# A change to a kernel

A Trainium2 kernel in Tile. Each change is traced through the code before it is run; then its result is given, and at the end why.

## The inputs

From the reference program:

~~~python
D_MODEL = 1024
BATCH = 1
SEQ = 512
DEPTH = 2
HEAD_DIM = 64
DIL_PAIRS = ((128, 1), (512, 4), (2048, 16))
N_DIL_GROUPS = len(DIL_PAIRS)
DIL_HEADS_PER_GROUP = 4
DIL_HEADS = N_DIL_GROUPS * DIL_HEADS_PER_GROUP
SB_HEADS = 4
DIL_WIDTH = DIL_HEADS * HEAD_DIM
SB_WIDTH = SB_HEADS * HEAD_DIM
DIL_OUT_WIDTH = DIL_HEADS_PER_GROUP * HEAD_DIM
N_BRANCHES = 2
IN_COLS = 3 * DIL_WIDTH + 3 * SB_WIDTH + N_BRANCHES * D_MODEL
D_FF = 2816
CONV_WIDTH = 3
ROPE_THETA = 500000.0
ROPE_DIM = HEAD_DIM // 4
Q_BLOCK = 128
NORM_EPS = 1e-5
MAX_POS_OFFSET = 4096
MASK_VALUE = -1e30
kernel_name = "hybrid_dilated_stickbreaking_convffn"
_drawn_inputs = setup_inputs
def setup_inputs(seed: int = 0) -> dict:
    key = jax.random.key(seed)
    ks = jax.random.split(key, 16)
    f32 = jnp.float32
    nrm = lambda k, shape, s: jax.random.normal(k, shape, f32) * s
    x = jax.random.normal(ks[0], (BATCH, SEQ, D_MODEL), f32)
    offset = jax.random.randint(ks[1], (BATCH, 1), 0, MAX_POS_OFFSET, dtype=jnp.int32)
    positions = offset + jnp.arange(SEQ, dtype=jnp.int32)[None, :]
    return {
        "x": x,
        "positions": positions,
        "norm_mix": 1.0 + nrm(ks[2], (DEPTH, D_MODEL), 0.05),
        "w_in": nrm(ks[3], (DEPTH, D_MODEL, IN_COLS), D_MODEL ** -0.5),
        "b_gate": nrm(ks[4], (DEPTH, N_BRANCHES * D_MODEL), 0.1),
        "w_proj_a": nrm(ks[5], (DEPTH, DIL_OUT_WIDTH, D_MODEL), DIL_OUT_WIDTH ** -0.5),
        "w_proj_b": nrm(ks[6], (DEPTH, SB_WIDTH, D_MODEL), SB_WIDTH ** -0.5),
        "w_out": nrm(ks[7], (DEPTH, D_MODEL, D_MODEL), D_MODEL ** -0.5),
        "norm_ffn": 1.0 + nrm(ks[8], (DEPTH, D_MODEL), 0.05),
        "w_up": nrm(ks[9], (DEPTH, D_MODEL, 2 * D_FF), D_MODEL ** -0.5),
        "conv_w": nrm(ks[10], (DEPTH, CONV_WIDTH, D_FF), CONV_WIDTH ** -0.5),
        "conv_b": nrm(ks[11], (DEPTH, D_FF), 0.02),
        "w_down": nrm(ks[12], (DEPTH, D_FF, D_MODEL), D_FF ** -0.5),
        "norm_final": 1.0 + nrm(ks[13], (D_MODEL,), 0.05),
    }
def setup_inputs(seed=0):
    import zlib
    import numpy as np
    out = dict(_drawn_inputs(seed))
    spreads = {}
    factors = {'b_gate': 2.758, 'conv_b': 4.159}
    for name, (base, spread) in spreads.items():
        noise = np.random.default_rng([zlib.crc32(name.encode()), seed]).standard_normal(out[name].shape)
        drawn = base * np.exp(spread * noise) if base else spread * noise
        out[name] = __import__('jax').numpy.asarray(drawn.astype(out[name].dtype))
    for name, factor in factors.items():
        out[name] = (out[name] * factor).astype(out[name].dtype)
    return out
~~~

## The kernel

This version passes the check below.

~~~python
import math
from contextlib import ExitStack
import numpy as np
import concourse.bass as bass
import concourse.tile as tile
from concourse import mybir
from concourse._compat import with_exitstack
F32 = mybir.dt.float32
F32R = mybir.dt.float32r
BF16 = mybir.dt.bfloat16
I32 = mybir.dt.int32
AF = mybir.ActivationFunctionType
ALU = mybir.AluOpType
AX = mybir.AxisListType
PSUM = bass.MemoryType.PSUM
L = 2
T = 512
D = 1024
KD = 8
FF = 2816
MF = 22
EPS = 1e-5
NEG = -1e30
GROUPS = (4, 4, 4, 4, 3, 3)
ND = 2
V_CHUNKS = (6, 7, 8, 11)
NRING = 20
NG = 16
NB = 28
H = (slice(0, 256), slice(256, 512))
NV = 120
MAGIC = 12582912.0
PI_LO = 3.1415925
C_ID, C_M0, C_M2, C_TRI, C_STR, C_INV, C_SGN = 0, 128, 384, 512, 640, 768, 769
C_N = 770
SHUF = [(i + 8) if i < 8 else (i - 8) if i < 16 else i for i in range(32)]
def ffn_order():
    out, prev, g0 = [], None, 0
    for n in GROUPS:
        for i in range(n):
            out.append(("up", g0, n, g0 + i))
            if prev:
                out += [("dn", *prev, c) for c in range(4 * i // n, 4 * (i + 1) // n)]
        prev, g0 = (g0, n), g0 + n
    return out + [("dn", *prev, c) for c in range(2)]
def weight_plan():
    plan = []
    c256 = lambda c: [(256 * c, 256 * c + 256)]
    for c in (9, 10, 11, 0, 3, 6, 1, 4, 7, 2, 5, 8):
        plan.append(("in", range(KD), c256(c)))
    for mp in range(4):
        plan.append(("in", range(KD), c256(12 + mp)))
        plan.append(("in", range(KD), c256(16 + mp)))
        plan.append(("p", range(4), c256(mp)))
    for c in range(4):
        plan.append(("out", range(KD), c256(c)))
    for what, g0, n, c in ffn_order():
        if what == "up":
            plan.append(("up", range(KD), [(128 * c, 128 * c + 128), (FF + 128 * c, FF + 128 * c + 128)]))
        elif g0 + n < MF:
            plan.append(("dn", range(g0, g0 + n), c256(c)))
        else:
            plan.append(("dn", range(g0, g0 + n), [(512 * c, 512 * c + 512)]))
    return plan
def plan_cols(p):
    return len(p[1]) * sum(b - a for a, b in p[2])
def shape_constants():
    c = np.zeros((128, C_N), np.float32)
    p = np.arange(128)[:, None]
    f = np.arange(128)[None, :]
    c[:, C_ID:C_ID + 128] = p == f
    c[:, C_M0:C_M0 + 128] = np.where(f >= p, 0.0, NEG)
    c[:, C_M0 + 128:C_M0 + 256] = np.where(f <= p, 0.0, NEG)
    c[:, C_M2:C_M2 + 128] = np.where((f <= p) & (p % 4 == f % 4), 0.0, NEG)
    c[:, C_TRI:C_TRI + 128] = np.where(p >= f, -1.0, 0.0)
    c[:, C_STR:C_STR + 128] = np.where(p < f, 0.0, NEG)
    inv = [float.fromhex(h) for h in ("0x1.0p+0", "0x1.8d275ep-3", "0x1.34119p-5", "0x1.ddee9cp-8",
                                      "0x1.72ba44p-10", "0x1.1f91fp-12", "0x1.be2188p-15", "0x1.5a0f4ep-17")]
    for r in range(128):
        d = r % 64
        if d < 16:
            c[r, C_INV] = inv[d % 8]
            c[r, C_SGN] = -1.0 if d < 8 else 1.0
    return c
@with_exitstack
def trunk(ctx: ExitStack, tc: tile.TileContext, xt_d, pos_d, cst_d, vec_d, w_d, out_d):
    nc = tc.nc
    V, S, G, PE = nc.vector, nc.scalar, nc.gpsimd, nc.tensor
    one = ctx.enter_context(tc.tile_pool(name="one", bufs=1))
    wp = ctx.enter_context(tc.tile_pool(name="wp", bufs=3))
    sp = ctx.enter_context(tc.tile_pool(name="sp", bufs=1))
    tp = ctx.enter_context(tc.tile_pool(name="tp", bufs=2))
    pa = ctx.enter_context(tc.tile_pool(name="pa", bufs=3, space=PSUM))
    pt = ctx.enter_context(tc.tile_pool(name="pt", bufs=5, space=PSUM))
    cnt = [0]
    def nm(s):
        cnt[0] += 1
        return f"{s}_{cnt[0]}"
    def slot(name, dt=F32):
        return sp.tile([128, 512], dt, tag="g", name=nm(name), bufs=NG)
    def bslot(name, dt=F32):
        return sp.tile([128, 512], dt, tag="b", name=nm(name), bufs=NB)
    def bslot_r(name):
        return bslot(name, F32R)
    def scratch(name, dt=F32):
        return temp(name, dt, bufs=4, tag="S")
    def temp(name, dt=F32, bufs=None, shape=(128, 512), tag=None):
        return tp.tile(list(shape), dt, tag=tag or name, name=nm(name), bufs=bufs)
    def acc():
        return pa.tile([128, 512], F32, tag="acc", name=nm("acc"))
    def att(name):
        return pt.tile([128, 512], F32, tag="att", name=nm(name))
    cst = one.tile([128, C_N], F32, name="cst")
    vec = one.tile([128, L * NV + 8], F32, name="vec")
    xa = one.tile([128, KD, T], F32, name="xa")
    x = [xa[:, k] for k in range(KD)]
    nc.scalar.dma_start(vec, vec_d)
    nc.sync.dma_start(xa[:, 0:2], xt_d[:, 0:2])
    ident = cst[:, C_ID:C_ID + 128]
    ones = one.tile([128, 128], F32, name="ones")
    V.memset(ones, 1.0)
    eps_t = one.tile([128, 1], F32, name="eps_t")
    V.memset(eps_t, EPS)
    half_pi = one.tile([128, 1], F32, name="half_pi")
    V.memset(half_pi, math.pi / 2)
    Ct = one.tile([128, T], F32, name="Ct")
    St = one.tile([128, T], F32, name="St")
    def rope_tables():
        pos = temp("t0", I32, tag="ta")
        nc.sync.dma_start(pos, bass.AP(tensor=pos_d.tensor, offset=pos_d.offset, ap=[[0, 128], [1, T]]))
        ang = temp("t1", tag="tb")
        V.tensor_copy(ang, pos)
        V.tensor_scalar(ang, ang, cst[:, C_INV:C_INV + 1], None, op0=ALU.mult)
        kf = temp("t2", tag="ta")
        V.tensor_scalar(kf, ang, 1.0 / (2 * math.pi), MAGIC, op0=ALU.mult, op1=ALU.add)
        V.tensor_scalar(kf, kf, -MAGIC, None, op0=ALU.add)
        c1 = 6.28125
        c2 = float(np.float32(np.round((2 * math.pi - c1) * 2.0 ** 20) / 2.0 ** 20))
        c3 = 2 * math.pi - c1 - c2
        for c in (c1, c2, c3):
            V.scalar_tensor_tensor(ang, kf, -c, ang, op0=ALU.mult, op1=ALU.add)
        V.tensor_scalar(ang, ang, PI_LO, -PI_LO, op0=ALU.min, op1=ALU.max)
        S.activation(St, ang, AF.Sin)
        V.tensor_scalar(St, St, cst[:, C_SGN:C_SGN + 1], None, op0=ALU.mult)
        ab = temp("t3", tag="ta")
        S.activation(ab, ang, AF.Abs)
        return preload(S.activation(Ct, ab, AF.Sin, bias=half_pi, scale=-1.0))
    def nat(ap):
        return ap.rearrange("p (i r) -> p r i", r=4)
    def per(ap):
        return ap.rearrange("p (r i) -> p r i", r=4)
    def norm_split(k, gcol, st):
        h, lo = bslot_r("xh"), bslot_r("xl")
        g = vec[:, gcol + k:gcol + k + 1]
        S.activation(h, x[k], AF.Copy, scale=g)
        V.scalar_tensor_tensor(lo, x[k], g, h.bitcast(F32), op0=ALU.mult, op1=ALU.subtract)
        st["x", k] = (h, lo)
    def slot_r(name):
        return slot(name, F32R)
    def sq_sum(k, st):
        i = k % 2
        if k < 2:
            st[i] = scratch("sqa")
            S.activation(st[i], x[k], AF.Square)
        else:
            q = temp("sq", tag="ta")
            S.activation(q, x[k], AF.Square)
            (V if i else G).tensor_tensor(st[i], st[i], q, ALU.add)
    LNEXP = "natural_log_exp_and_others"
    def preload(after):
        with tc.issue_after(after.ins):
            return S.preload_act_table_set(LNEXP)
    def r_cols(blocks, pre):
        n = len(blocks)
        ps = att("ss")
        for c, b in enumerate(blocks):
            PE.matmul(ps[:, c:c + 1], b, ones[:, 0:1], start=True, stop=True)
        v, y, t = (temp(w, shape=(128, 8))[:, :n] for w in ("nv", "ny", "nt"))
        V.tensor_scalar(v, ps[:, :n], 1.0 / D, EPS, op0=ALU.mult, op1=ALU.add)
        with tc.issue_after(pre.ins):
            S.activation(y, v, AF.Ln)
        S.activation(y, y, AF.Exp, scale=-0.5)
        V.tensor_tensor(t, y, y, ALU.mult)
        V.tensor_tensor(t, t, v, ALU.mult)
        V.tensor_scalar(t, t, -0.5, 1.5, op0=ALU.mult, op1=ALU.add)
        V.tensor_tensor(y, y, t, ALU.mult)
        return y
    def r_rows(y, n):
        rp = att("rb")
        for b in range(n):
            PE.transpose(rp[:, 128 * b:128 * b + 128], y[:, b:b + 1].to_broadcast([128, 128]), ident)
        return rp
    def rsq(st, pre, perm):
        a = st[0]
        V.tensor_tensor(a, a, st[1], ALU.add)
        blocks = [a[:, b * 128:(b + 1) * 128] for b in range(4)]
        if perm:
            blocks += [nat(a)[:, b] for b in range(4)]
        y = r_cols(blocks, pre)
        r = one.tile([128, T], F32, tag="rbc", name=nm("rbc"), bufs=1)
        S.activation(r, r_rows(y, 4), AF.Copy)
        return r, y
    wpos = [0]
    plan = weight_plan()
    offs = np.cumsum([0] + [plan_cols(p) for p in plan])
    def wraw():
        l, i = divmod(wpos[0], len(plan))
        wpos[0] += 1
        n, nk = plan_cols(plan[i]), len(plan[i][1])
        raw = wp.tile([128, 2048], F32, tag="raw", name=nm("raw"), bufs=2)
        for c in range(0, n, 1024 if wpos[0] == 1 else 2048):
            e = min(n, c + (1024 if wpos[0] == 1 else 2048))
            nc.sync.dma_start(raw[:, c:e], w_d[l, :, int(offs[i]) + c:int(offs[i]) + e])
        return raw, n, nk, plan[i][0]
    def wsplit(src, n=512):
        hi = wp.tile([128, 512], F32R, tag="w", name=nm("hi"), bufs=NRING)
        lo = wp.tile([128, 512], F32R, tag="w", name=nm("lo"), bufs=NRING)
        S.activation(hi[:, :n], src, AF.Copy)
        V.tensor_tensor(lo[:, :n], src, hi[:, :n].bitcast(F32), ALU.subtract)
        return hi, lo
    def wchunk(what, raw=None):
        raw, n, nk, name = raw or wraw()
        assert name == what
        parts = [wsplit(raw[:, c:min(n, c + 512)], min(n, c + 512) - c) for c in range(0, n, 512)]
        def get(m, k):
            i = m * nk + k
            return [t[:, i % 4 * 128:i % 4 * 128 + 128] for t in parts[i // 4]]
        get.rows = lambda k: [t[:, k % 2 * 256:k % 2 * 256 + 256] for t in parts[k // 2]]
        return get
    def proj(ps, w, xs, m, k0=0, cols=slice(0, T)):
        n = len(xs)
        ps = ps[:, cols]
        for k in range(n):
            h, lo = xs[k][0][:, cols], xs[k][1][:, cols]
            a, b = w(m, k0 + k)
            PE.matmul(ps, a, h, start=k == 0, stop=False)
            PE.matmul(ps, a, lo, start=False, stop=False)
            PE.matmul(ps, b, h, start=False, stop=k == n - 1)
    def split(src, mk, name):
        h, lo = mk(name + "h"), mk(name + "l")
        S.activation(h, src, AF.Copy)
        V.tensor_tensor(lo, src, h.bitcast(F32), ALU.subtract)
        return h, lo
    def vproj(w, xs, rt, perm):
        vv = []
        for half in range(2):
            ps = acc().rearrange("p (b c) -> p b c", b=2)
            vt = bslot("v").rearrange("p (b c) -> p b c", b=2)
            for b2 in range(2):
                b = 2 * half + b2
                def tk(t):
                    if perm:
                        return nat(t)[:, b]
                    return t[:, b * 128:(b + 1) * 128]
                for k in range(KD):
                    h, lo = tk(xs[k][0]), tk(xs[k][1])
                    a, b_ = w.rows(k)
                    PE.matmul(ps[:, b2], h, a, start=k == 0, stop=False)
                    PE.matmul(ps[:, b2], lo, a, start=False, stop=False)
                    PE.matmul(ps[:, b2], h, b_, start=False, stop=k == KD - 1)
                S.activation(vt[:, b2], ps[:, b2], AF.Copy, scale=rt[:, b:b + 1])
            vv += [vt[:, 0], vt[:, 1]]
        return vv
    def rope_evac(ps, rC, rS, perm):
        t1 = temp("t0", tag="ta")
        V.tensor_tensor(t1, ps, rC, ALU.mult)
        t2 = temp("t1", tag="tb")
        V.stream_shuffle(t2, ps, SHUF)
        V.tensor_tensor(t2, t2, rS, ALU.mult)
        o = bslot("qk")
        if perm:
            V.tensor_tensor(per(o), nat(t1), nat(t2), ALU.add)
        else:
            V.tensor_tensor(o, t1, t2, ALU.add)
        return o
    def bc(ap, n):
        return ap[:, None, :].to_broadcast([128, n, ap.shape[1]])
    def dil_unit(q, k, vv, u, kbs, mask, mst, dst, num):
        nb = len(kbs)
        W = nb * 128
        nps = att("num").rearrange("p (n t) -> p n t", n=4)
        pTs = []
        pss = [att("qk") for _ in range(2)]
        for pr in range(2):
            for j in range(2):
                r0 = 64 * j
                PE.matmul(pss[j][:, pr * W:(pr + 1) * W], q[pr][r0:r0 + 64, u * 128:(u + 1) * 128],
                          k[pr][r0:r0 + 64, kbs[0] * 128:kbs[0] * 128 + W], start=True, stop=True)
        for j in range(2):
            sc = scratch("sc")
            scv = sc[:, :2 * W].rearrange("p (h w) -> p h w", h=2)
            V.scalar_tensor_tensor(scv, pss[j][:, :2 * W].rearrange("p (h w) -> p h w", h=2), 0.125, bc(mask, 2),
                                   op0=ALU.mult, op1=ALU.add)
            V.tensor_reduce(mst[:, u, j::2], scv, AX.X, ALU.max)
            ng = temp("ng", shape=(128, 2))
            V.tensor_scalar(ng, mst[:, u, j::2], -1.0, None, op0=ALU.mult)
            ptp = att("pt").rearrange("p (n t) -> p n t", n=4)
            for i in range(2):
                S.activation(scv[:, i], scv[:, i], AF.Exp, bias=ng[:, i:i + 1],
                             accum_out=dst[:, u, 2 * i + j:2 * i + j + 1])
                for b in range(nb):
                    PE.transpose(ptp[:, i * nb + b], scv[:, i, b * 128:(b + 1) * 128], ident)
            pT = temp("pT", shape=(128, 514), bufs=3, tag="au")[:, 0:512].rearrange("p (n t) -> p n t", n=4)
            S.activation(pT[:, :2 * nb], ptp[:, :2 * nb], AF.Copy)
            pTs.append(pT)
        for pr in range(2):
            for b in range(nb):
                for j in range(2):
                    h = 2 * pr + j
                    PE.matmul(nps[64 * j:64 * j + 64, pr], vv[kbs[b]][:, h * 64:(h + 1) * 64], pTs[j][:, pr * nb + b],
                              start=b == 0, stop=b == nb - 1, skip_group_check=True)
        for pr in range(2):
            S.activation(num[pr][:, u * 128:(u + 1) * 128], nps[:, pr], AF.Copy)
    def sb_head(q, k, h):
        r0, pr = 64 * (h % 2), h // 2
        zs, hs, ls = [], [], []
        for i in range(4):
            n = T - 128 * i
            z = att("z")[:, :n]
            PE.matmul(z, k[pr][r0:r0 + 64, i * 128:(i + 1) * 128], q[pr][r0:r0 + 64, i * 128:], start=True,
                      stop=False, skip_group_check=True)
            PE.matmul(z[:, :128], id_b, str_b, start=False, stop=False, skip_group_check=True)
            e = temp("t0", tag="ta")[:, :n]
            S.activation(e, z, AF.Abs)
            S.activation(e, e, AF.Exp, scale=-1.0)
            S.activation(e, e, AF.Ln, bias=1.0)
            s = temp("t1", tag="tb")[:, :n]
            V.scalar_tensor_tensor(s, z, 0.0, e, op0=ALU.max, op1=ALU.add)
            if i < 3:
                fh, fl = slot_r("sh"), slot_r("sl")
            o = 256 if i == 3 else 0
            sh, sl = fh[:, o:o + n], fl[:, o:o + n]
            S.activation(sh, s, AF.Copy)
            V.tensor_tensor(sl, s, sh.bitcast(F32), ALU.subtract)
            zs.append(z), hs.append(sh), ls.append(sl)
        A = []
        for i in (3, 2, 1, 0):
            z = zs[i]
            PE.matmul(z, tri, hs[i], start=False, stop=False, skip_group_check=True)
            PE.matmul(z, tri, ls[i], start=False, stop=i == 3, skip_group_check=True)
            for j in range(i + 1, 4):
                o = z[:, 128 * (j - i):]
                PE.matmul(o, neg1, hs[j], start=False, stop=False, skip_group_check=True)
                PE.matmul(o, neg1, ls[j], start=False, stop=j == 3, skip_group_check=True)
            if i != 2:
                fa = slot("A")
            o = 256 if i == 3 else 0
            a = fa[:, o:o + T - 128 * i]
            S.activation(a, z, AF.Exp)
            A.insert(0, a)
        return A
    def sb_pair(q, k, vv, pr):
        As = [sb_head(q, k, 2 * pr + j) for j in range(2)]
        ps = att("pv")
        for i in range(4):
            for j in range(2):
                h = 2 * pr + j
                PE.matmul(ps[64 * j:64 * j + 64, i * 128:], vv[i][:, h * 64:(h + 1) * 64], As[j][i],
                          start=i == 0, stop=i == 3, skip_group_check=True)
        return split(ps, slot_r, "yb")
    vcol = lambda l: l * NV
    st = {}
    first = wraw()
    for k in range(2, KD, 2):
        nc.sync.dma_start(xa[:, k:k + 2], xt_d[:, k:k + 2])
    nc.sync.dma_start(cst, cst_d)
    for k in range(KD):
        norm_split(k, vcol(0), st)
        sq_sum(k, st)
    pre = S.preload_act_table_set(LNEXP)
    tri = one.tile([128, 128], F32R, name="tri")
    V.tensor_copy(tri, cst[:, C_TRI:C_TRI + 128])
    neg1 = one.tile([128, 128], F32R, name="neg1")
    V.tensor_scalar(neg1, ones, -1.0, None, op0=ALU.mult)
    id_b = one.tile([128, 128], BF16, name="id_b")
    V.tensor_copy(id_b, ident)
    str_b = one.tile([128, 128], BF16, name="str_b")
    V.tensor_copy(str_b, cst[:, C_STR:C_STR + 128])
    def final_out(j, sqs, pre):
        a = sqs[:, 0]
        V.tensor_tensor(a, a, sqs[:, 1], ALU.add)
        rp = r_rows(r_cols([a[:, 0:128], a[:, 128:256]], pre), 2)
        g = L * NV
        for k0 in range(0, KD, 2):
            o = slot("o").rearrange("p (k t) -> p k t", k=2)
            for k in range(2):
                V.scalar_tensor_tensor(o[:, k], x[k0 + k][:, H[j]], vec[:, g + k0 + k:g + k0 + k + 1], rp[:, 0:256],
                                       op0=ALU.mult, op1=ALU.mult)
            (nc.sync if k0 % 4 else nc.scalar).dma_start(out_d[:, k0:k0 + 2, H[j]], o)
    for l in range(L):
        b0 = vcol(l)
        c_ffn, c_bg, c_cw, c_cb = b0 + 8, b0 + 16, b0 + 32, b0 + 98
        xs = [st["x", k] for k in range(KD)]
        r, rt = rsq(st, pre, True)
        def sb_qk(sc):
            nonlocal first
            w = wchunk("in", first)
            first = None
            o = []
            for m in range(2):
                ps = acc()
                proj(ps, w, xs, m)
                t = bslot("sbq")
                V.scalar_tensor_tensor(t, ps, sc, r, op0=ALU.mult, op1=ALU.mult)
                o.append(t)
            return o
        q = sb_qk(0.125)
        kk = sb_qk(1.0)
        vv = vproj(wchunk("in"), xs, rt[:, 0:4], False)
        if l == 0:
            rope_tables()
        rC = one.tile([128, T], F32, tag="rC", name=nm("rC"))
        rS = one.tile([128, T], F32, tag="rS", name=nm("rS"))
        V.tensor_tensor(rC, r, Ct, ALU.mult)
        V.tensor_tensor(rS, r, St, ALU.mult)
        yb = [sb_pair(q, kk, vv, pr) for pr in range(2)]
        mst, dst, num = [], [], []
        for g in range(3):
            mst.append(temp(f"mst{g}", shape=(128, 4, 4)))
            dst.append(temp(f"dst{g}", shape=(128, 4, 4)))
            perm = g > 0
            qk = []
            for _ in range(2):
                w = wchunk("in")
                o = []
                for m in range(2):
                    ps = acc()
                    proj(ps, w, xs, m)
                    o.append(rope_evac(ps, rC, rS, perm))
                qk.append(o)
            vv = vproj(wchunk("in"), xs, rt[:, 4:8] if perm else rt[:, 0:4], perm)
            num.append([slot("num") for _ in range(2)])
            tri_m = cst[:, C_M0 + 128:C_M0 + 256]
            for u in range(4):
                if g:
                    kbs, mk = (u,), cst[:, C_M2:C_M2 + 128] if g == 2 else tri_m
                else:
                    kbs, mk = ((u - 1, u), cst[:, C_M0:C_M0 + 256]) if u else ((0,), tri_m)
                dil_unit(qk[0], qk[1], vv, u, kbs, mk, mst[g], dst[g], num[g])
        ml = temp("ml", shape=(128, 3, 2, 16))
        for g in range(3):
            dflat, mflat = dst[g].rearrange("p a b -> p (a b)"), mst[g].rearrange("p a b -> p (a b)")
            ld = temp("ld", shape=(128, 16))
            S.activation(ld, dflat, AF.Ln)
            V.tensor_copy(ml[:, g, 0], mflat)
            V.tensor_tensor(ml[:, g, 1], mflat, ld, ALU.add)
        m0 = temp("m0", shape=(128, 4, 2, 4))
        for j in range(2):
            V.tensor_copy(m0[:, :, j], ml[:, 0, j].rearrange("p (b h) -> p b h", b=4))
        ps = att("tr0")
        for b in range(4):
            PE.transpose(ps[0:8, b * 128:(b + 1) * 128], m0[:, b].rearrange("p a b -> p (a b)"), ident)
        rows = scratch("rows")
        V.tensor_copy(per(rows[0:8]), nat(ps[0:8]))
        ps = att("tr1")
        for u in range(4):
            PE.transpose(ps[:, u * 8:(u + 1) * 8], rows[0:8, u * 128:(u + 1) * 128], ident[0:8, 0:8])
        for j in range(2):
            V.tensor_copy(ml[:, 0, j].rearrange("p (b h) -> p b h", b=4),
                          ps[:, :32].rearrange("p (b j h) -> p b j h", b=4, j=2)[:, :, j])
        mx = temp("mx", shape=(128, 16))
        V.tensor_tensor(mx, ml[:, 0, 1], ml[:, 1, 1], ALU.max)
        V.tensor_tensor(mx, mx, ml[:, 2, 1], ALU.max)
        ex = temp("ex", shape=(128, 3, 2, 16))
        mxb = mx[:, None, :].to_broadcast([128, 6, 16])
        V.tensor_tensor(ex.rearrange("p g j n -> p (g j) n"), ml.rearrange("p g j n -> p (g j) n"), mxb, ALU.subtract)
        last_exp = S.activation(ex, ex, AF.Exp)
        sm = temp("sm", shape=(128, 16))
        V.tensor_tensor(sm, ex[:, 0, 1], ex[:, 1, 1], ALU.add)
        V.tensor_tensor(sm, sm, ex[:, 2, 1], ALU.add)
        V.reciprocal(sm, sm)
        uu = []
        for g in range(3):
            uu.append([])
            for pr in range(2):
                e = scratch("uu")
                def v4(a):
                    return a.rearrange("p (u h) -> p u h", h=4)[:, :, 2 * pr:2 * pr + 2][:, :, :, None].to_broadcast(
                        [128, 4, 2, 64])
                V.tensor_tensor(e.rearrange("p (u h c) -> p u h c", u=4, h=2), v4(ex[:, g, 0]), v4(sm), ALU.mult)
                uu[g].append(e)
        ya = []
        for pr in range(2):
            a = temp("ya", tag="s1")
            for g in (1, 2, 0):
                ps = att("ub")
                for u in range(4):
                    PE.transpose(ps[:, u * 128:(u + 1) * 128], uu[g][pr][:, u * 128:(u + 1) * 128], ident)
                n = num[g][pr]
                if g == 1:
                    V.tensor_tensor(a, ps, n, ALU.mult)
                else:
                    t = temp("t0", tag="ta")
                    if g == 2:
                        V.tensor_tensor(t, ps, n, ALU.mult)
                        V.tensor_tensor(a, a, t, ALU.add)
                    else:
                        V.tensor_tensor(per(t), per(ps), nat(n), ALU.mult)
                        b_ = temp("t1", tag="tb")
                        V.tensor_tensor(nat(b_), per(a), per(t), ALU.add)
            ya.append(split(b_, slot_r, "ya"))
        mixed = []
        for mp in range(4):
            gt = []
            for br in range(2):
                w = wchunk("in")
                for j in range(2):
                    ps = acc()
                    proj(ps, w, xs, j)
                    t = slot("gp")
                    V.tensor_tensor(t, ps, r, ALU.mult)
                    c = c_bg + 8 * br + 2 * mp + j
                    with tc.issue_after(last_exp.ins):
                        last_act = S.activation(t, t, AF.Sigmoid, bias=vec[:, c:c + 1])
                    gt.append(t)
            w = wchunk("p")
            for j in range(2):
                for br, y in enumerate((ya, yb)):
                    ps = att("yp")
                    proj(ps, w, y, j, k0=2 * br)
                    V.tensor_tensor(gt[2 * br + j], ps, gt[2 * br + j], ALU.mult)
                V.tensor_tensor(gt[j], gt[j], gt[2 + j], ALU.add)
                mixed.append(split(gt[j], bslot_r if len(mixed) < 6 else slot_r, "mx"))
        st = {}
        pre = preload(last_act)
        for m in range(KD):
            if m % 2 == 0:
                w = wchunk("out")
            ps = acc()
            proj(ps, w, mixed, m % 2)
            V.tensor_tensor(x[m], ps, x[m], ALU.add)
            norm_split(m, c_ffn, st)
            sq_sum(m, st)
        xs = [st["x", k] for k in range(KD)]
        r, _ = rsq(st, pre, False)
        BT = {}
        def b_ops():
            for n in ("11", "2", "1", "3", "21", "22", "4"):
                for kp in range(2):
                    BT[n, kp] = (bslot_r("Bh"), bslot_r("Bl"))
            for k in range(4):
                hs = []
                for kk in (k, k + 4):
                    h = scratch("h")
                    g = vec[:, c_ffn + kk:c_ffn + kk + 1]
                    V.scalar_tensor_tensor(h, x[kk], g, r, op0=ALU.mult, op1=ALU.mult)
                    hs.append(h)
                b11, b12, b21, b22 = hs[0][:, H[0]], hs[0][:, H[1]], hs[1][:, H[0]], hs[1][:, H[1]]
                t, u = temp("T", tag="s1"), scratch("T")
                t1, t2, t3, t4 = t[:, H[0]], t[:, H[1]], u[:, H[0]], u[:, H[1]]
                G.tensor_tensor(t1, b12, b11, ALU.subtract)
                G.tensor_tensor(t2, b22, t1, ALU.subtract)
                G.tensor_tensor(t3, b22, b12, ALU.subtract)
                G.tensor_tensor(t4, b21, t2, ALU.subtract)
                for n, src in (("11", b11), ("2", t2), ("1", t1), ("3", t3), ("21", b21), ("22", b22), ("4", t4)):
                    hi, lo = (a[:, 256 * (k % 2):256 * (k % 2) + 256] for a in BT[n, k // 2])
                    S.activation(hi, src, AF.Copy)
                    V.tensor_tensor(lo, src, hi.bitcast(F32), ALU.subtract)
        def sprod(ps, w, n, start):
            a, b = w
            for k in range(4):
                hi, lo = (t[:, 256 * (k % 2):256 * (k % 2) + 256] for t in BT[n, k // 2])
                c = slice(128 * k, 128 * k + 128)
                PE.matmul(ps, a[:, c], hi, start=start and k == 0, stop=False, skip_group_check=True)
                PE.matmul(ps, a[:, c], lo, start=False, stop=False, skip_group_check=True)
                PE.matmul(ps, b[:, c], hi, start=False, stop=k == 3, skip_group_check=True)
        def strassen(raw, au, bt):
            a11, a12, a21, a22 = (raw[:, 512 * i:512 * i + 512] for i in range(4))
            X, Y, Z, W = (p[:, 0:256] for p in (acc(), att("Y"), acc(), att("V")))
            S1, S2 = scratch("S"), scratch("S")
            G.tensor_tensor(S1, a21, a22, ALU.add)
            V.tensor_tensor(S2, S1, a11, ALU.subtract)
            sprod(X, wsplit(a11), "11", True)
            s1 = temp("s1")
            p1, U2 = s1[:, H[0]], s1[:, H[1]]
            S.activation(p1, X, AF.Copy)
            sprod(Y, wsplit(S2), "2", True)
            V.tensor_tensor(U2, Y, p1, ALU.add)
            sprod(Z, wsplit(S1), "1", True)
            t5 = p1
            V.tensor_tensor(t5, Z, U2, ALU.add)
            G.tensor_tensor(a21, a11, a21, ALU.subtract)
            sprod(W, wsplit(a21), "3", True)
            V.tensor_tensor(bt[:, H[1]], W, t5, ALU.add)
            sprod(X, wsplit(a12), "21", False)
            S.activation(au[:, 2:258], X, AF.Copy)
            G.tensor_tensor(a11, a12, S2, ALU.subtract)
            sprod(Z, wsplit(a11), "22", False)
            V.tensor_tensor(au[:, 258:514], Z, U2, ALU.add)
            sprod(W, wsplit(a22), "4", False)
            V.tensor_tensor(bt[:, H[0]], W, U2, ALU.add)
        def up(m):
            if m == ND:
                b_ops()
            au = temp("au", shape=(128, 514), bufs=3)
            G.memset(au[:, 0:2], 0.0)
            cw = [vec[:, c_cw + 22 * j + m:c_cw + 22 * j + m + 1] for j in range(3)]
            cv, gt = temp("cv", tag="ta"), temp("gt", tag="tb")
            if m < ND:
                w = wchunk("up")
                pa_, pb_ = acc(), acc()
                proj(pa_, w, xs, 0)
                proj(pb_, w, xs, 1)
                V.tensor_tensor(au[:, 2:514], pa_, r, ALU.mult)
                V.tensor_tensor(gt, pb_, r, ALU.mult)
            else:
                raw = wraw()
                assert raw[3] == "up"
                strassen(raw[0], au, gt)
            S.activation(cv, au[:, 2:514], AF.Identity, scale=cw[2], bias=vec[:, c_cb + m:c_cb + m + 1])
            V.scalar_tensor_tensor(cv, au[:, 1:513], cw[1], cv, op0=ALU.mult, op1=ALU.add)
            V.scalar_tensor_tensor(cv, au[:, 0:512], cw[0], cv, op0=ALU.mult, op1=ALU.add)
            last = S.activation(cv, cv, AF.Silu)
            V.tensor_tensor(gt, gt, cv, ALU.mult)
            gs[m] = split(gt, slot_r, "g")
            return last
        st, gs = {}, {}
        for what, g0, n, c in ffn_order():
            if what == "up":
                last_act = up(c)
                continue
            ys = [gs[m] for m in range(g0, g0 + n)]
            if g0 + n < MF:
                w = wchunk("dn")
                for j in range(2):
                    m = 2 * c + j
                    ps = att("dn")
                    proj(ps, w, ys, j)
                    V.tensor_tensor(x[m], ps, x[m], ALU.add)
                continue
            if c == 0:
                pre = preload(last_act)
                ws = []
            ws.append(wchunk("dn"))
            if l + 1 < L:
                for m in range(4 * c, 4 * c + 4):
                    ps = att("dn")
                    proj(ps, ws[c], ys, m % 4)
                    V.tensor_tensor(x[m], ps, x[m], ALU.add)
                    norm_split(m, vcol(l + 1), st)
                    sq_sum(m, st)
            elif c == 1:
                for j in range(2):
                    sqs = scratch("sqa").rearrange("p (i t) -> p i t", i=2)
                    for m in range(KD):
                        ps = att("dn")
                        proj(ps, ws[m // 4], ys, m % 4, cols=H[j])
                        V.tensor_tensor(x[m][:, H[j]], ps[:, H[j]], x[m][:, H[j]], ALU.add)
                        i = m % 2
                        if m < 2:
                            S.activation(sqs[:, i], x[m][:, H[j]], AF.Square)
                        else:
                            q = temp("sq", tag="ta")[:, 0:256]
                            S.activation(q, x[m][:, H[j]], AF.Square)
                            (V if i else G).tensor_tensor(sqs[:, i], sqs[:, i], q, ALU.add)
                    final_out(j, sqs, pre)
def kernel(x, positions, norm_mix, w_in, b_gate, w_proj_a, w_proj_b, w_out, norm_ffn, w_up, conv_w, conv_b, w_down,
           norm_final):
    import concourse.bacc as _bacc
    import concourse.tile as _tile
    from concourse import mybir as _mybir
    from concourse.bass_utils import run_bass_kernel_spmd as _run
    A = np.asarray
    con = np.ascontiguousarray
    cols = lambda a: A(a).reshape(-1, 128).T
    vec = np.concatenate(
        [b for l in range(L) for b in (cols(A(norm_mix)[l]), cols(A(norm_ffn)[l]), cols(A(b_gate)[l]),
                                       cols(A(conv_w)[l]), cols(A(conv_b)[l]))] + [cols(norm_final)], axis=1)
    mats = {"in": A(w_in), "p": np.concatenate([A(w_proj_a), A(w_proj_b)], axis=1), "out": A(w_out), "up": A(w_up),
            "dn": A(w_down)}
    def chunk(name, ks, rng):
        w = mats[name].reshape(L, -1, 128, mats[name].shape[2])[:, ks.start:ks.stop]
        w = np.concatenate([w[..., a:b] for a, b in rng], axis=3)
        if name == "in" and rng[0][0] // 256 in V_CHUNKS:
            return w.transpose(0, 2, 1, 3).reshape(L, 128, -1)
        w = w.reshape(L, len(ks), 128, -1, 128)
        return w.transpose(0, 2, 3, 1, 4).reshape(L, 128, -1)
    arrays = {
        "xt": con(A(x).reshape(T, KD, 128).transpose(2, 1, 0)),
        "pos": con(A(positions).reshape(1, T)),
        "cst": shape_constants(),
        "vec": con(vec),
        "w": con(np.concatenate([chunk(*p) for p in weight_plan()], axis=2)),
    }
    nc = _bacc.Bacc("TRN2", target_bir_lowering=False, num_devices=1)
    args = [nc.dram_tensor(f"in_{n}_dram", a.shape, _mybir.dt.from_np(a.dtype), kind="ExternalInput").ap()
            for n, a in arrays.items()]
    out = nc.dram_tensor("out_0_dram", (128, KD, T), F32, kind="ExternalOutput").ap()
    with _tile.TileContext(nc) as tc:
        trunk(tc, *args, out)
    r = _run(nc, [{f"in_{n}_dram": a for n, a in arrays.items()}], core_ids=[0])
    return con(r.results[0]["out_0_dram"].transpose(2, 1, 0)).reshape(1, T, D)
~~~

## The check

Each version is built for the chip and then run in the instruction-level simulator with its race detector on. The run must end, and the outputs must be finite and agree with the reference within bounds. A version can fail by a data race, a semaphore race, a deadlock, NaN or inf, wrong values, a read of memory that it has not written, or a refusal by the build. The simulator fills memory that was never written with NaN and refuses most reads of bytes that still belong to an earlier tile. Tile gives a tile its slot at its first write; tiles of one tag take their slots in the order in which the code first writes them, while other ready work may be reordered; a deadlock over slots is found when the kernel is built.

## Change 1, to the kernel above

~~~diff
--- before.py
+++ after.py
@@ -22,7 +22,7 @@
 EPS = 1e-5
 NEG = -1e30
 GROUPS = (4, 4, 4, 4, 3, 3)
-ND = 2
+ND = 3
 V_CHUNKS = (6, 7, 8, 11)
 NRING = 20
 NG = 16
@@ -158,14 +158,13 @@
     def slot_r(name):
         return slot(name, F32R)
     def sq_sum(k, st):
-        i = k % 2
-        if k < 2:
-            st[i] = scratch("sqa")
-            S.activation(st[i], x[k], AF.Square)
+        if k == 0:
+            st["a"] = scratch("sqa")
+            S.activation(st["a"], x[k], AF.Square)
         else:
             q = temp("sq", tag="ta")
             S.activation(q, x[k], AF.Square)
-            (V if i else G).tensor_tensor(st[i], st[i], q, ALU.add)
+            G.tensor_tensor(st["a"], st["a"], q, ALU.add)
     LNEXP = "natural_log_exp_and_others"
     def preload(after):
         with tc.issue_after(after.ins):
@@ -191,8 +190,7 @@
             PE.transpose(rp[:, 128 * b:128 * b + 128], y[:, b:b + 1].to_broadcast([128, 128]), ident)
         return rp
     def rsq(st, pre, perm):
-        a = st[0]
-        V.tensor_tensor(a, a, st[1], ALU.add)
+        a = st["a"]
         blocks = [a[:, b * 128:(b + 1) * 128] for b in range(4)]
         if perm:
             blocks += [nat(a)[:, b] for b in range(4)]
@@ -538,24 +536,27 @@
             for n in ("11", "2", "1", "3", "21", "22", "4"):
                 for kp in range(2):
                     BT[n, kp] = (bslot_r("Bh"), bslot_r("Bl"))
+            hs = []
+            for k in range(KD):
+                h = slot("h")
+                V.scalar_tensor_tensor(h, x[k], vec[:, c_ffn + k:c_ffn + k + 1], r, op0=ALU.mult, op1=ALU.mult)
+                hs.append(h)
+            t = [slot("T") for _ in range(4)]
+            u = [slot("T") for _ in range(4)]
+            src = {}
             for k in range(4):
-                hs = []
-                for kk in (k, k + 4):
-                    h = scratch("h")
-                    g = vec[:, c_ffn + kk:c_ffn + kk + 1]
-                    V.scalar_tensor_tensor(h, x[kk], g, r, op0=ALU.mult, op1=ALU.mult)
-                    hs.append(h)
-                b11, b12, b21, b22 = hs[0][:, H[0]], hs[0][:, H[1]], hs[1][:, H[0]], hs[1][:, H[1]]
-                t, u = temp("T", tag="s1"), scratch("T")
-                t1, t2, t3, t4 = t[:, H[0]], t[:, H[1]], u[:, H[0]], u[:, H[1]]
-                G.tensor_tensor(t1, b12, b11, ALU.subtract)
-                G.tensor_tensor(t2, b22, t1, ALU.subtract)
-                G.tensor_tensor(t3, b22, b12, ALU.subtract)
-                G.tensor_tensor(t4, b21, t2, ALU.subtract)
-                for n, src in (("11", b11), ("2", t2), ("1", t1), ("3", t3), ("21", b21), ("22", b22), ("4", t4)):
-                    hi, lo = (a[:, 256 * (k % 2):256 * (k % 2) + 256] for a in BT[n, k // 2])
-                    S.activation(hi, src, AF.Copy)
-                    V.tensor_tensor(lo, src, hi.bitcast(F32), ALU.subtract)
+                b11, b12, b21, b22 = hs[k][:, H[0]], hs[k][:, H[1]], hs[k + 4][:, H[0]], hs[k + 4][:, H[1]]
+                src[k] = {"11": b11, "12": b12, "21": b21, "22": b22, "1": t[k][:, H[0]], "2": t[k][:, H[1]],
+                          "3": u[k][:, H[0]], "4": u[k][:, H[1]]}
+            for n, a, b, eng in (("11",) * 3 + (None,), ("1", "12", "11", G), ("2", "22", "1", G), ("3", "22", "12", G),
+                                 ("21",) * 3 + (None,), ("22",) * 3 + (None,), ("4", "21", "2", G)):
+                for k in range(4):
+                    sk = src[k]
+                    if eng:
+                        eng.tensor_tensor(sk[n], sk[a], sk[b], ALU.subtract)
+                    hi, lo = (q[:, 256 * (k % 2):256 * (k % 2) + 256] for q in BT[n, k // 2])
+                    S.activation(hi, sk[n], AF.Copy)
+                    V.tensor_tensor(lo, sk[n], hi.bitcast(F32), ALU.subtract)
         def sprod(ps, w, n, start):
             a, b = w
             for k in range(4):
~~~

### Trace

1. Diff, in order.
 - `ND` 2 to 3: `up(2)` becomes a direct product, and `b_ops()` runs at m == 3.
 - `sq_sum`: one accumulator `st["a"]` (tag `S`) in place of `st[0]`, `st[1]`; every add is on `G`.
 - `rsq`: reads `st["a"]`, and the joining add is gone.
 - `b_ops`: eight `h` tiles, four `t` and four `u`, all from `slot(...)`, tag `g`, bufs 16. The old code used `scratch` (tag `S`, 4 bufs) and `temp(..., tag="s1")`. The loop nest is now operand name outside, k inside.

2. `ND` and the weight stream. `up(m)` for m = 2 takes `w = wchunk("up")`. The plan entry is eight k-blocks by 256 columns, 2048 columns, four `wsplit` parts. `get(m, k)` uses i = m*8+k, so m=0 reads parts 0 and 1, and m=1 reads parts 2 and 3. The same chunk is 2048 columns for `strassen`, so `offs` is unchanged. The direct path reads `xs`, which is `st["x", k]` captured before `st, gs = {}, {}`. Is `xs` still held at m = 2? `BT` tiles take tag `b` only when first written, in `b_ops()` at m = 3, and the `up(2)` reads come earlier in the code. This closes.

3. Tag `b` at m = 3. `BT` has 7 names * 2 kp * 2 tiles = 28, equal to `NB`. The `xs` tiles are 16; their last reader is `up(2)`. The first six `mixed` splits (12 tiles) were last read in the `out` projection. No earlier `b` tile needs anything from `b_ops`, so 28 slots can come free. The first writes now run "11" kp 0, "11" kp 1, "2".. in the loop's own order ("11", "1", "2", ...); allocation follows first writes, so the `tile()` order does not matter.

4. `sq_sum` chain. k=0 writes `st["a"]` by `S.activation`. k=1..7 write `q` (tag `ta`, two bufs) and add on `G`. `G` touches SBUF only, so the rule that GpSimd has no PSUM port is kept. `rsq` feeds `a` to PE matmuls after the seventh add; the dependence is on the same tile, so a semaphore orders it. Key `"a"` cannot clash with `("x", k)`. In the layer change, `st` is rebuilt by `{}` before `norm_split` and `sq_sum` fill it again. Are `st[0]` or `st[1]` read elsewhere? The last-layer tail uses its own `sqs`, and `final_out` adds `sqs[:, 0]` and `sqs[:, 1]`. No stale reader remains. The sum order differs only by rounding.

5. `b_ops` arithmetic. For k = 0: `src[0]["1"]` = b12 - b11, `"2"` = b22 - "1", `"3"` = b22 - b12, `"4"` = b21 - "2". These are the old t1, t2, t3, t4. Each tuple has four fields; `("11",) * 3 + (None,)` gives n, a, b, eng. "2" comes after "1", and "4" after "2". The `hi, lo` slice is 256*(k%2) of `BT[n, k // 2]`, which matches `sprod`. Values are right if the code can run.

6. Tag `g`, live tiles when `b_ops()` begins. `up(m)` ends with `gs[m] = split(gt, slot_r, "g")`, two `g` tiles each. At m = 3, `gs[0]`, `gs[1]` and `gs[2]` exist: 6 tiles. Who reads them? `ffn_order()` with `GROUPS[0] = 4` gives up 0, up 1, up 2, up 3, up 4, and then dn (0, 4, c = 0). All eight column outputs of dn (0, 4) read all of `gs[0..3]`. Their last reads are therefore after up(3). Six of the 16 slots are held. The `gp`, `ya`, `yb` and last `mixed` tiles have finished readers by then, so 10 slots can be had.

7. First writes of tag `g` inside `b_ops`. The `h` loop writes eight tiles, hs[0]..hs[7]: 6 + 8 = 14 held. The "11" pass only reads hs[0..3]. The "1" pass on `G` writes t[0]: 15, then t[1]: 16. k = 2 writes t[2], which needs a 17th slot. Which of the 16 can be released?
 - hs[0..3]: the "3" pass reads `b12`, `eng.tensor_tensor(sk["3"], sk["22"], sk["12"])`.
 - hs[4..7]: the "3" pass reads `b22`; "21", "22" and "4" read them too.
 - t[0], t[1]: read by the "2" pass and by "4", which takes "2" from `t`.
 - gs[0..2]: the dn reads.

8. Could reordering open one? hs[0] is held by "3" at k = 0, which is the first write of u[0], also tag `g`. Tiles of one tag are first written in code order, so u[0] comes after t[2] and t[3]. hs[4] has the same reader. t[0] needs "4" at k = 0, which writes the second half of u[0]. So no `h` or `t` tile can be freed before t[2] has its slot.

9. Could the `gs` tiles go first? dn (0, 4, c) multiplies `ys[3]` = `gs[3]`, whose `split` first-writes two `g` tiles after u[3] in code order. `gs[3]` also comes from `strassen`, which reads `BT["4", kp]`, made from "4", made from `t` and `u`. Running only the k = 0..2 matmuls early does not help: freeing `gs[0]` needs all eight dn outputs, each in an `att` bank of which there are five, and each bank is freed only after the product with `gs[3]`. The `Y` and `V` tiles of `strassen` also come ahead of the dn tiles in tag `att`. The cycle is: t[2] waits for a slot, the slot waits for u[0] or for `gs[3]`, and those wait for t[2].

10. Count over any schedule: 16 simultaneous tiles are needed in `b_ops` at the point of u[0]'s first write even without `gs`, since hs (8), t (4) and u[0] are all alive. 8 + 4 + 1 = 13, plus 6 is 19, above 16. The old block used `scratch` (4) and `s1`, released per k, so it made no such claim on tag `g`. Timing cannot change this count.

11. Other places. The sum of SBUF does not grow, since tags and bufs are unchanged. The subtracts on `G` and the `scalar_tensor_tensor` on `V` have SBUF operands. No unwritten half is read: each `t` and `u` half is written before its `S.activation`.

12. Weighing. The arithmetic, the accumulator and the plan hold. The slot cycle on tag `g` at t[2] in the first layer is certain on every schedule and is met while slots are being assigned at build, ahead of any value. A cycle of tiles waiting for slots is a deadlock, not a lack of SBUF space. The forecast is a deadlock.

Verdict before the run: it deadlocks (chance of passing: 3 in 100).

### Result

The version deadlocked.

~~~text
DeadlockException: Deadlock detected!
Tile raw_872_4112 (needed by I-4113, InstDMACopy from kernel.py::211) is waiting for a slot of tag 'raw' of pool 'wp' (bufs=2); all of that tag's slots are held by raw_838_3929, raw_862_4070.
Tile au_903_4291 (needed by I-4292, InstMemset from kernel.py::597) is waiting for a slot of tag 'au' of pool 'tp' (bufs=3); all of that tag's slots are held by au_808_3780, au_835_3925, au_869_4108.
Tile T_802_3702 (needed by I-3722, InstTensorTensor from kernel.py::556) is waiting for a slot of tag 'g' of pool 'sp' (bufs=16); all of that tag's slots are held by T_800_3700, T_801_3701, gh_730_3486, gh_746_3569, gh_762_3652, gl_731_3487, gl_747_3570, gl_763_3653, h_792_3684, h_793_3686, h_794_3688, h_795_3690, h_796_3692, h_797_3694, h_798_3696, h_799_3698.
Tile acc_841_3933 (needed by I-3978, InstMatmult from kernel.py::565) is waiting for a slot of tag 'acc' of pool 'pa' (bufs=3); all of that tag's slots are held by acc_812_3786, acc_814_3788, acc_839_3931.
Tile hi_856_4027 (needed by I-4029, InstActivation from kernel.py::216) is waiting for a slot of tag 'w' of pool 'wp' (bufs=20); all of that tag's slots are held by hi_821_3812, hi_823_3829, hi_825_3847, hi_827_3864, hi_829_3882, hi_831_3899, hi_848_3957, hi_850_3974, hi_852_3992, hi_854_4009, lo_822_3813, lo_824_3830, lo_826_3848, lo_828_3865, lo_830_3883, lo_832_3900, lo_849_3958, lo_851_3975, lo_853_3993, lo_855_4010.
If the tiles on a line above must be live at the same time, raise bufs= for their tag or give some of them another tag.
  line 690, in kernel: with _tile.TileContext(nc) as tc:
~~~

## Trying a fix

Step 7 found it: `T_802_3702` is `t[2]`, refused a `g` slot by six `gh`/`gl`, eight `h` and `T_800`, `T_801`. `raw_872`, `au_903`, `acc_841` and `hi_856` are waits behind it. A repair must hold `b_ops` to ten `g` tiles; overwriting dead operands keeps its loop order.

~~~diff
--- before.py
+++ after.py
@@ -542,11 +542,10 @@
                 V.scalar_tensor_tensor(h, x[k], vec[:, c_ffn + k:c_ffn + k + 1], r, op0=ALU.mult, op1=ALU.mult)
                 hs.append(h)
-            t = [slot("T") for _ in range(4)]
-            u = [slot("T") for _ in range(4)]
+            t = [slot("T") for _ in range(2)]
             src = {}
             for k in range(4):
                 b11, b12, b21, b22 = hs[k][:, H[0]], hs[k][:, H[1]], hs[k + 4][:, H[0]], hs[k + 4][:, H[1]]
-                src[k] = {"11": b11, "12": b12, "21": b21, "22": b22, "1": t[k][:, H[0]], "2": t[k][:, H[1]],
-                          "3": u[k][:, H[0]], "4": u[k][:, H[1]]}
+                src[k] = {"11": b11, "12": b12, "21": b21, "22": b22, "1": b11, "2": t[k // 2][:, H[k % 2]],
+                          "3": b12, "4": b21}
             for n, a, b, eng in (("11",) * 3 + (None,), ("1", "12", "11", G), ("2", "22", "1", G), ("3", "22", "12", G),
                                  ("21",) * 3 + (None,), ("22",) * 3 + (None,), ("4", "21", "2", G)):
~~~

Eight `h` and two `T` beside six `gs` tiles make exactly 16, the set the message shows already placed. `"1"` replaces `b11` after its split, `"3"` replaces `b12` after `"1"` read it, and `"4"` replaces `b21` after `"21"`; values stay. `gs[3]` can wait for `h` releases, which need no later `g` tile. The risks are the zero slack and a second fault that the deadlock hid, such as an ordering in the single accumulator; both look small. Chance of passing: 88 in 100.

The patched version passed the check.

The run confirms that the cycle on tag `g` is gone and that nothing behind it fails the check; the patched version was not run on a chip. The patch cures the fault for the check with all four k still live. It gives up separate storage for "1", "3" and "4": "1" now waits for the "11" splits and "4" for the "21" splits. At 16 of 16, tag `g` has no slack. The bound of ten live tiles that the try states holds only while `NG` stays 16; the message also names raising `bufs=`, which was not tried.

## Why change 1 failed

The rule comes from how Tile gives out slots: a tile gets its slot at its first write, tiles of one tag take slots in code order, and a slot returns only after its holder's last reader. A holder whose last reader has to wait for the waiting tile cannot give way before that tile has its slot; if every holder of the tag's slots is such a one, the build deadlocks. Before the change, `b_ops()` drew its `h`, `t` and `u` tiles from tags `S` and `s1` and finished with them in each k.

On a chip. The build stops while the instructions are being ordered, so no program exists and nothing reaches a chip.

The trace in hindsight. The forecast was right. Step 7 decided it by naming `t[2]` as the seventeenth tile, and the message's holders match its count. Steps 8 and 9 closed the release paths through `u[0]` and `gs[3]`.

Step 10 is false where it says "16 simultaneous tiles are needed in `b_ops` at the point of u[0]'s first write even without `gs`". Its own sum gives 8 + 4 + 1 = 13; only with the six `gs` tiles does it reach 19. Step 3 also contradicts itself on the first writes of `BT`: after "11" kp 1 comes "1", not "2", as the loop order that it quotes shows. Neither slip touches the forecast.

The failing run stopped at the build, so it tested no arithmetic. The patched version ran to the end with the single accumulator, `ND = 3` and the operand-outer loop in place, and its values were within bounds.

To carry over. When a loop that built and dropped scratch tiles per trip is turned inside out so all trips stay live, count the new tiles together with the long-lived holders of their tag at each first write, and check whether each holder's last reader comes behind the waiting tile.
